# A change to a kernel

A Trainium2 kernel in raw Bass for eight cores. Each change is traced through the code before it is run; then its result is given, and at the end why.

## The inputs

From the reference program:

~~~python
D_MODEL = 1024
BATCH = 1
SEQ = 1024
DEPTH = 1
N_HEADS_A = 16
N_KV_A = 2
HEAD_DIM_A = 64
GROUP_A = N_HEADS_A // N_KV_A
CMP_BLOCK = 32
CMP_STRIDE = 16
CMP_HIDDEN = 128
SEL_BLOCK = 64
SEL_TOPK = 16
WINDOW = 512
Q_BLOCK = 128
N_HEADS_R = 4
KEY_DIM_R = 128
VAL_DIM_R = 256
RET_CHUNK = 128
D_FF = ((8 * D_MODEL + 767) // 768) * 256
ROPE_THETA = 10000.0
EPS = 1e-6
NEG = -1e30
BIG = 1e9
W_Q_A = N_HEADS_A * HEAD_DIM_A
W_KV_A = 3 * 2 * N_KV_A * HEAD_DIM_A
W_G_A = 3 * N_HEADS_A
W_Q_R = N_HEADS_R * KEY_DIM_R
W_K_R = N_HEADS_R * KEY_DIM_R
W_V_R = N_HEADS_R * VAL_DIM_R
W_G_R = N_HEADS_R * VAL_DIM_R
W_MERGE = 2 * D_MODEL
IN_WIDTHS = (W_Q_A, W_KV_A, W_G_A, W_Q_R, W_K_R, W_V_R, W_G_R, W_MERGE)
IN_SPLITS = tuple(int(v) for v in np.cumsum(IN_WIDTHS)[:-1])
N_IN = sum(IN_WIDTHS)
kernel_name = "nsa_retention_gated_hybrid_block"
_drawn_inputs = setup_inputs
def setup_inputs(seed: int = 0) -> dict:
    key = jax.random.key(seed)
    ks = jax.random.split(key, 20)
    f32 = jnp.float32
    L = DEPTH
    nrm = lambda k, shape, s: jax.random.normal(k, shape, f32) * s
    gain = lambda k: 1.0 + 0.1 * jax.random.normal(k, (L, D_MODEL), f32)
    cmp_in = CMP_BLOCK * HEAD_DIM_A
    return {
        "x": jax.random.normal(ks[0], (BATCH, SEQ, D_MODEL), f32),
        "g_pre_mix": gain(ks[1]),
        "w_in": nrm(ks[2], (L, D_MODEL, N_IN), D_MODEL ** -0.5),
        "cmp_pos_k": nrm(ks[3], (L, CMP_BLOCK, HEAD_DIM_A), 0.1),
        "cmp_w1_k": nrm(ks[4], (L, cmp_in, CMP_HIDDEN), cmp_in ** -0.5),
        "cmp_w2_k": nrm(ks[5], (L, CMP_HIDDEN, HEAD_DIM_A), CMP_HIDDEN ** -0.5),
        "cmp_pos_v": nrm(ks[6], (L, CMP_BLOCK, HEAD_DIM_A), 0.1),
        "cmp_w1_v": nrm(ks[7], (L, cmp_in, CMP_HIDDEN), cmp_in ** -0.5),
        "cmp_w2_v": nrm(ks[8], (L, CMP_HIDDEN, HEAD_DIM_A), CMP_HIDDEN ** -0.5),
        "w_branch_a": nrm(ks[9], (L, N_HEADS_A * HEAD_DIM_A, D_MODEL), (N_HEADS_A * HEAD_DIM_A) ** -0.5),
        "w_branch_b": nrm(ks[10], (L, N_HEADS_R * VAL_DIM_R, D_MODEL), (N_HEADS_R * VAL_DIM_R) ** -0.5),
        "w_out": nrm(ks[11], (L, D_MODEL, D_MODEL), D_MODEL ** -0.5),
        "g_post_mix": gain(ks[12]),
        "g_pre_ffn": gain(ks[13]),
        "w_ffn_gate": nrm(ks[14], (L, D_MODEL, D_FF), D_MODEL ** -0.5),
        "w_ffn_up": nrm(ks[15], (L, D_MODEL, D_FF), D_MODEL ** -0.5),
        "w_ffn_down": nrm(ks[16], (L, D_FF, D_MODEL), D_FF ** -0.5),
        "g_post_ffn": gain(ks[17]),
    }
def setup_inputs(seed=0):
    import zlib
    import numpy as np
    out = dict(_drawn_inputs(seed))
    spreads = {}
    factors = {'cmp_pos_k': 8.0}
    for name, (base, spread) in spreads.items():
        noise = np.random.default_rng([zlib.crc32(name.encode()), seed]).standard_normal(out[name].shape)
        drawn = base * np.exp(spread * noise) if base else spread * noise
        out[name] = __import__('jax').numpy.asarray(drawn.astype(out[name].dtype))
    for name, factor in factors.items():
        out[name] = (out[name] * factor).astype(out[name].dtype)
    return out
~~~

## The kernel

This version passes the check below. Parts that the changes do not touch are left out, as marked.

~~~python
from contextlib import ExitStack
import concourse.bass as bass
from concourse import mybir
F32 = mybir.dt.float32
FR = mybir.dt.float32r
ALU = mybir.AluOpType
ACT = mybir.ActivationFunctionType
AX = mybir.AxisListType
P = 128
CORES = 8
S = 1024
D = 1024
KC = D // P
CH = S // P
OWN = CH - 1
WIN0 = OWN - 4
NWIN = CH - WIN0
HALF = 512
DH = 64
KV = 2
HEADS = 16
# ... lines 22 to 27 left out
ATT_SCALE = DH ** -0.5
# ... lines 29 to 31 left out
FILLERS = ("gate",) * 2 + ("merge",) * 4 + ("b",) * 2
# ... lines 33 to 56 left out
N_MASK = 2 * P + DH
C_W2K, C_W2V = C_MASK + N_MASK, C_MASK + N_MASK + P
C_POS = C_W2V + DH
# ... lines 60 to 62 left out
def layer(nc, xt_d, x_d, w_d, const_d, rope_d, pad_d, gain_d, out_d):
    with ExitStack() as ctx:
        def sem(name):
            return ctx.enter_context(nc.semaphore(name))
        def tile(scope, name, shape, dt=F32):
            return scope.enter_context(nc.sbuf_tensor(name, [P, *shape], dt))
        def weight_slots(scope, name, n):
# ... lines 70 to 72 left out
            return [(raw[:, i, :], lo[:, i, :], hi[:, i, :]) for lo in [tile(scope, f"w_lo_{name}", [n, BLOCK], FR)]
                    for hi in [tile(scope, f"w_hi_{name}", [n, BLOCK], FR)] for i in range(n)]
        slots = weight_slots(ctx, "ring", 4)
        const = tile(ctx, "const_table", [N_CONST])
# ... lines 77 to 82 stand in the diff
        ident = const[:, C_ID:C_ID + P]
        scb = ExitStack()
        G = tile(scb, "ret_state_pre", [KC, RH * P])
# ... lines 86 to 88 left out
        wsel, ysum = tile(sck, "sel_weight_T", [2, P]), tile(sck, "att_y_parts", [2 * P])
# ... lines 90 to 95 left out
        wrows = tile(scv, "win_kv_rows", [2, NWIN, P])
# ... lines 97 to 101 left out
        xr = tile(sc1, "x_rows", [2, D])
        xsh = tile(sc1, "x_rows_hi", [D], FR)
        xsl = tile(sc1, "x_rows_lo", [D], FR)
# ... lines 105 to 121 left out
        klw = tile(sc2, "win_k_lo_pad", [KV, NWIN * P], FR)
        kch = tile(sc2, "cmp_k_hi", [KV, DH], FR)
        kcl = tile(sc2, "cmp_k_lo", [KV, DH], FR)
        maskr = tile(sc2, "masks_r", [N_MASK], FR)
        identr = tile(sc2, "ident_r", [P], FR)
        gates = tile(sc2, "gates", [3 * HEADS])
# ... lines 128 to 130 left out
        qrow = tile(sc2b, "q_rows", [D])
        qt = tile(sc2b, "q_rope_part", [HALF])
# ... lines 133 to 143 left out
        sc3 = ExitStack()
        q2 = tile(sc3, "q_hi_lo", [HEADS, P], FR)
        q1 = tile(sc3, "q_hi_one", [4, P], FR)
        Pw = tile(sc3, "probs_win_cmp", [3, NWIN * P + DH])
# ... lines 148 to 156 stand in the diff
        sco = ExitStack()
        vS = tile(sco, "sel_v_hi_lo", [CH, KV, P], FR)
        vW = tile(sco, "win_v_hi_lo", [NWIN, KV, P], FR)
# ... lines 160 to 163 left out
        glog = tile(scg, "ret_gate", [D])
# ... lines 165 to 168 left out
        gain = tile(sc4, "gain_rows", [3, D])
        tile(sc4, "left_free", [768])
        tile(sc4, "gates_and_branches_in_place", [4 * D])
        slots += weight_slots(sc4, "last", 2)
        sc4a = ExitStack()
        tb = tile(sc4a, "branch_b_gated", [D])
        mix = tile(sc4a, "mix", [D])
# ... lines 176 to 180 left out
        xown = tile(sc4, "x_own", [D])
        xg = tile(sc4, "x_own_gained", [D])
# ... lines 183 to 198 left out
        def split_of(b):
            _, lo, hi = slots[SLOT[b]]
# ... lines 201 to 216 left out
        def split_act(act, b):
# ... lines 218 to 220 left out
            nc.scalar.activation(split_of(b)[0], raw_of(b), ACT.Copy).then_inc(block_hi, 1)
        def half_split_act(act, b, half):
# ... lines 223 to 225 left out
            done = nc.scalar.activation(split_of(b)[0][:, at], raw_of(b)[:, at], ACT.Copy)
            if half == 1:
                done.then_inc(block_hi, 1)
# ... lines 229 to 231 left out
        def wait_hi(engine, b):
            if b in DVE_HI:
                engine.wait_ge(block_hi_dve, DVE_HI.index(b) + 1)
            else:
                engine.wait_ge(block_hi, sum(e not in DVE_HI for e in range(b + 1)))
        def split_pool(pool, b):
            wait_hi(pool, b)
            hi, lo = split_of(b)
            nc.gpsimd.tensor_tensor(lo, raw_of(b), hi.bitcast(F32), ALU.subtract).then_inc(block_lo_pool, 1)
        def half_split_pool(pool, b, half):
# ... lines 242 to 244 left out
            hi, lo = split_of(b)
            done = nc.gpsimd.tensor_tensor(lo[:, at], raw_of(b)[:, at], hi[:, at].bitcast(F32), ALU.subtract)
            if half == 1:
                done.then_inc(block_lo_pool, 1)
# ... lines 249 to 253 left out
        def split_dve(dve, b):
            wait_hi(dve, b)
            hi, lo = split_of(b)
            nc.vector.tensor_tensor(lo, raw_of(b), hi.bitcast(F32), ALU.subtract).then_inc(block_lo, 1)
# ... lines 258 to 261 left out
        def project_pe(pe, out, xh, xl, b, n, per, k0=0, k1=KC, wait=True, count=True):
            for k in range(k0, k1):
# ... lines 264 to 268 left out
                hi, lo = split_of(blk)
                at = slice(r * n, (r + 1) * n)
                mm = matmul3(out, xh[:, k, :], xl[:, k, :], hi[:, at], lo[:, at], k == 0, k == KC - 1)
                if count and r == per - 1:
                    mm.then_inc(multiplied, 1)
            return mm
        xt_loaded, xr_loaded = [sem(f"x_T_loaded{i}") for i in range(2)], [sem(f"x_rows_loaded{i}") for i in range(2)]
# ... lines 276 to 281 stand in the diff
        kp_hi, kp_lo, xs_hi, xs_lo = sem("ret_k_hi"), sem("ret_k_lo"), sem("x_rows_hi"), sem("x_rows_lo")
        g_done, g_added = sem("ret_pre_done"), sem("ret_pre_added")
        def x_of(c):
            return (xh0, xl0) if c % 2 == 0 else (xh1, xl1)
        XH, XL = x_of(OWN)
        def key_rows(c):
            return kodd[:] if c % 2 == OWN % 2 else kev[:]
        def state_pe(pe, c):
            pe.wait_ge(kp_lo, c + 1)
            pe.wait_ge(xs_lo, c + 1)
            for f in range(KC):
# ... lines 293 to 295 left out
                at = slice(f * P, (f + 1) * P)
                matmul3(ps[:, 5 + i % 3, :], xsh[:, at], xsl[:, at], kph[:, c % 2, :], kpl[:, c % 2, :],
                        True, True).then_inc(g_done, 1)
        def stage1_pe(pe):
            for c in range(CH):
# ... lines 301 to 304 left out
                if c == 0:
                    project_pe(pe, ps[:, 0, :], xh, xl, B_KV, HALF, 4, 0, 4, count=False)
                    pe.wait_ge(x_lo, x_n(0))
                project_pe(pe, ps[:, c % 2, :], xh, xl, B_KV, HALF, 4, 0 if c else 4, wait=c == 0, count=False).then_inc(kv_done, 1)
                if c >= 2:
                    pe.wait_ge(kr_out, RH * (c - 1))
                project_pe(pe, ps[:, 3 + c % 2, :], xh, xl, B_KR, HALF, 4, wait=c == 0, count=False).then_inc(kr_done, 1)
# ... lines 312 to 322 left out
        def x_hi_act(act, c, first=False):
# ... lines 324 to 329 left out
            nc.scalar.activation(x_of(c)[0][:, k], xt[:, c % 2, k], ACT.Copy).then_inc(x_hi, 1)
# ... lines 331 to 347 left out
        def stage1_act(act):
# ... lines 349 to 361 left out
            for c in range(CH):
# ... lines 363 to 367 left out
                for dst, at in ((vs, 2 * P), (vcr, 3 * P), (rows, 0)):
                    w = 2 * P if dst is rows else P
                    done = nc.scalar.activation(dst[:, c, :], ps[:, c % 2, at:at + w], ACT.Copy, scale=rstd[:, c:c + 1])
                done.then_inc(kv_out, 1)
# ... lines 372 to 379 left out
                for h in range(RH):
                    at = slice(h * P, (h + 1) * P)
                    nc.scalar.activation(key_rows(c)[:, at], ps[:, 3 + c % 2, at], ACT.Copy,
                                         scale=kscale[:, c, h:h + 1]).then_inc(kr_out, 1)
                if c >= WIN0:
                    act.wait_ge(kw_done, c - WIN0 + 1)
                    nc.scalar.activation(wrows[:, :, c - WIN0, :], ps[:, 2, 0:2 * P].rearrange("p (a n) -> p a n", a=2), ACT.Copy,
                                         scale=rstd[:, c:c + 1]).then_inc(kw_out, 1)
# ... lines 388 to 395 left out
        def x_lo_dve(dve, c, first=False):
# ... lines 397 to 399 left out
            nc.vector.tensor_tensor(xl[:, k], xt[:, c % 2, k], xh[:, k].bitcast(F32), ALU.subtract).then_inc(x_lo, 1)
        def x_mean_dve(dve, c):
            col = slice(c, c + 1)
            dve.wait_ge(x_sq, c + 1)
            nc.vector.tensor_scalar(ms[:, col], ss[:, col], 1.0 / D, EPS, ALU.mult, ALU.add).then_inc(x_ms, 1)
        def x_scale_dve(dve, c):
            col = slice(c, c + 1)
            dve.wait_ge(x_rms, c + 1)
            nc.vector.reciprocal(rstd[:, col], rms[:, col]).then_inc(x_rstd, 1)
            dve.wait_ge(x_rstd, c + 1)
            decay = const[:, C_DK + RH * c:C_DK + RH * (c + 1)]
            if c < OWN:
                nc.vector.tensor_scalar(kscale[:, c, :], decay, rstd[:, col], rstd[:, col], ALU.mult, ALU.mult)\
# ... lines 413 to 418 stand in the diff
                dve.wait_ge(g_done, i + 1)
                g = const[:, C_GT + f:C_GT + f + 1]
                if c == 0:
                    nc.vector.tensor_scalar(G[:, f, :], ps[:, 5 + i % 3, :], g, None, ALU.mult).then_inc(g_added, 1)
                else:
                    dve.wait_ge(g_added, i - KC + 1)
                    nc.vector.scalar_tensor_tensor(out=G[:, f, :], in0=ps[:, 5 + i % 3, :], scalar=g, in1=G[:, f, :],
                                                   op0=ALU.mult, op1=ALU.add).then_inc(g_added, 1)
        def keys_lo_dve(dve, c):
            dve.wait_ge(kp_hi, c + 1)
            nc.vector.tensor_tensor(kpl[:, c % 2, :], key_rows(c), kph[:, c % 2, :].bitcast(F32), ALU.subtract).then_inc(kp_lo, 1)
        def rows_lo_dve(dve, c):
            dve.wait_ge(xs_hi, c + 1)
            nc.vector.tensor_tensor(xsl[:], xr[:, c % 2, :], xsh[:].bitcast(F32), ALU.subtract).then_inc(xs_lo, 1)
        def stage1_dve(dve):
            def first_block(at, hi_done, lo_done):
                dve.wait_ge(hi_done, 1)
                hi, lo = split_of(0)
                nc.vector.tensor_tensor(lo[:, at], raw_of(0)[:, at], hi[:, at].bitcast(F32), ALU.subtract).then_inc(lo_done, 1)
            dve.wait_ge(gains_loaded, 16)
            x_lo_dve(dve, 0, first=True)
            first_block(slice(0, BLOCK // 2), first_hi, first_lo)
            x_lo_dve(dve, 0)
            first_block(slice(BLOCK // 2, BLOCK), block_hi, block_lo)
# ... lines 443 to 465 left out
        def rope_pool(pool, x, part, table, heads, half, done):
# ... lines 467 to 471 left out
            tt(p4[:, :, 0, :], x4[:, :, 1, :], of(2), ALU.mult).then_inc(rope_step, 1)
# ... lines 473 to 534 left out
        qa_out, gate_out, qr_out = sem("q_out"), sem("gate_out"), sem("ret_q_out")
# ... lines 536 to 547 left out
        rs_own = rstd[:, OWN:OWN + 1]
# ... lines 549 to 576 left out
        def mlp_pe(pe, t):
# ... lines 578 to 583 left out
            src = (kcs, vcs)[t]
# ... lines 585 to 606 left out
        Q_BANKS, CMP_BANK = (2, 0), 1
# ... lines 608 to 669 left out
        def turned_keys_act(act, i):
            hi, _, at, w = turned_keys(i)
            act.wait_ge(t_done, i + 1)
            for v in range(KV):
                half = slice(64 * v, 64 * v + 64)
                done = nc.scalar.activation(hi[half, v, at], ps[half, t_bank(i), 0:w], ACT.Copy)
            done.then_inc(t_act, 1)
        def turned_keys_dve(dve, i):
            hi, lo, at, w = turned_keys(i)
            dve.wait_ge(t_act, i + 1)
            for v in range(KV):
                half = slice(64 * v, 64 * v + 64)
                done = nc.vector.tensor_tensor(lo[0:64, v, at], ps[half, t_bank(i), 0:w], hi[half, v, at].bitcast(F32),
                                               ALU.subtract)
            done.then_inc(t_dve, 1)
# ... lines 685 to 687 left out
        def turned_cmp_act(act, i):
            dst, at = turned_cmp(i)
            act.wait_ge(t_done, i + 1)
            nc.scalar.activation(dst[0:64, 0, at], ps[0:64, t_bank(i), :], ACT.Copy).then_inc(t_act, 1)
# ... lines 692 to 695 left out
        def state_split_act(act, h):
# ... lines 697 to 700 left out
            nc.scalar.activation(GH[:], G[:, :, h * P:(h + 1) * P], ACT.Copy).then_inc(gs_hi, 1)
        def state_split_dve(dve, h):
            dve.wait_ge(gs_hi, h + 1)
            nc.vector.tensor_tensor(GL[:], G[:, :, h * P:(h + 1) * P], GH[:].bitcast(F32), ALU.subtract).then_inc(gs_lo, 1)
        def value_out_act(act, h):
# ... lines 706 to 708 left out
            nc.scalar.activation(vo[:, h % 2, :], ps[:, vr_bank(h), 0:DV], ACT.Copy, scale=rs_own).then_inc(vo_out, 1)
# ... lines 710 to 712 left out
        def hidden_act(act, t):
            act.wait_ge(cmp_mlp, t + 1)
            nc.scalar.activation(hb[:, t:t + 1], hidden_of(t)[:, 0, NCMP + 1:NCMP + 2], ACT.Copy).then_inc(cmp_hb, 1)
            act.wait_ge(cmp_hb, t + 1)
            nc.scalar.activation(hid[:, t, :].rearrange("p (v n) -> p v n", v=KV), hidden_of(t)[:, :, 0:NCMP], ACT.Gelu_apprx_tanh, bias=hb[:, t:t + 1])\
                .then_inc(cmp_hid, 1)
        def o_out_act(act, h):
            act.wait_ge(o_done, h + 1)
            nc.scalar.activation(ret[:, h, :], ps[:, O_BANKS[h], 0:DV], ACT.Copy).then_inc(o_out, 1)
        def stage2_act(act):
            for b in range(B_QA + 1, B_GATE + 1):
                split_act(act, b)
            turned_keys_act(act, T_KS0)
# ... lines 726 to 735 stand in the diff
            turned_cmp_act(act, T_VC1)
            split_act(act, B_VR)
            act.wait_ge(multiplied, n_mult(B_GATE))
            nc.scalar.activation(gates[:], ps[:, 2, 0:48], ACT.Copy, scale=rs_own).then_inc(gate_out, 1)
# ... lines 740 to 742 left out
            for h in range(RH):
                at = slice(h * P, (h + 1) * P)
                nc.scalar.activation(qrr[:, at], ps[:, 3, at], ACT.Copy, scale=qscale[:, h:h + 1]).then_inc(qr_out, 1)
# ... lines 746 to 749 left out
            nc.scalar.activation(kT[:, 0:256], ps[:, t_bank(T_K), 0:256], ACT.Copy).then_inc(t_act, 1)
# ... lines 751 to 757 left out
            nc.scalar.activation(qdT[:, 0:256], ps[:, t_bank(T_Q), 0:256], ACT.Copy).then_inc(t_act, 1)
# ... lines 759 to 764 left out
            nc.scalar.activation(gates[:], gates[:], ACT.Exp, scale=-1.0).then_inc(g_exp, 1)
# ... lines 766 to 769 left out
            nc.scalar.activation(kch[:, :, 0:NCMP], ps[:, CMP_BANK, 0:KV * NCMP].rearrange("p (v n) -> p v n", v=KV), ACT.Copy)\
                .then_inc(cmp_out, 1)
            nc.scalar.activation(vC[0:NCMP, :, 0:DH], ps[0:NCMP, CMP_BANK, 256:256 + P].rearrange("p (v n) -> p v n", v=KV),
                                 ACT.Copy).then_inc(cmp_out, 1)
# ... lines 774 to 784 left out
        def turned_q_act(act, g):
            act.wait_ge(tq_done, g + 1)
# ... lines 787 to 796 stand in the diff
                src = ps[64 * a:64 * a + 64, Q_BANKS[g], :].rearrange("p (h n) -> p h n", h=4)
                done = nc.vector.tensor_tensor(q2[64:128, 8 * g + a:8 * g + 8:2, :], src,
                                               q2[0:64, 8 * g + a:8 * g + 8:2, :].bitcast(F32), ALU.subtract)
            done.then_inc(q_lo, 1)
# ... lines 801 to 803 left out
        def stage2_dve(dve):
# ... lines 805 to 814 left out
            nc.vector.tensor_scalar(qscale[:], const[:, C_DQ:C_DQ + RH], rs_own, None, ALU.mult).then_inc(q_scale, 1)
# ... lines 816 to 818 left out
            for t, x in enumerate((kcs, vcs)):
                for v in range(KV):
                    done = nc.vector.tensor_copy(x[:, v, S:S + 32:2], const[:, C_POS + 16 * t:C_POS + 16 * (t + 1)])
                done.then_inc(cmp_pos, 1)
# ... lines 823 to 839 left out
            nc.vector.tensor_tensor(im[:], ps[:, INNER_BANK, :], const[:, C_DEC:C_DEC + RH * P], ALU.mult).then_inc(im_out, 1)
# ... lines 841 to 849 left out
            dve.wait_ge(cmp_mlp, 2)
            nc.vector.memset(q1[64:128].bitcast(F32), 0.0).then_inc(q_zero, 1)
# ... lines 852 to 858 stand in the diff
            nc.vector.reciprocal(gates[:], gates[:]).then_inc(g_inv, 1)
            dve.wait_ge(g_inv, 1)
            nc.vector.tensor_scalar(gates[:, 0:48:3], gates[:, 0:48:3], const[:, C_VALID:C_VALID + 1], None, ALU.mult)\
# ... lines 862 to 865 left out
            nc.vector.tensor_tensor(kcl[0:64, :, 0:NCMP], ps[0:64, CMP_BANK, 0:KV * NCMP].rearrange("p (v n) -> p v n", v=KV),
                                    kch[0:64, :, 0:NCMP].bitcast(F32), ALU.subtract).then_inc(cmp_lo, 1)
            nc.vector.tensor_tensor(vC[0:NCMP, :, DH:P], ps[0:NCMP, CMP_BANK, 256:256 + P].rearrange("p (v n) -> p v n", v=KV),
                                    vC[0:NCMP, :, 0:DH].bitcast(F32), ALU.subtract).then_inc(cmp_lo, 1)
# ... lines 870 to 879 left out
        def norm_stats_dve(dve):
# ... lines 881 to 884 left out
            nc.vector.tensor_scalar(lnv[:, 0, :], mv[:, :, 1], EPS, None, ALU.add).then_inc(ln_ve, 1)
        def norm_dve(dve, h):
            if h == 0:
                dve.wait_ge(ln_std, 1)
                nc.vector.reciprocal(lnv[:, 2, :], lnv[:, 1, :]).then_inc(ln_rs, 1)
                dve.wait_ge(ln_rs, 1)
            nc.vector.tensor_scalar(ret[:, h, :], ret[:, h, :], mv[:, h, 0:1], lnv[:, 2, h:h + 1],
                                    ALU.subtract, ALU.mult).then_inc(ret_ln, 1)
        def norm_pool(pool):
# ... lines 894 to 896 left out
            nc.gpsimd.tensor_tensor(flat, flat, glog[:], ALU.mult).then_inc(r_y, 1)
        def stage2_pool(pool):
            split_pool(pool, B_QA + 2)
            pool.wait_ge(qa_out, 1)
            rope_pool(pool, qrow[:, 0:HALF], qt[:], const[:, C_ROPEA:C_ROPEA + 96], 8, 32, q_roped)
            for t, (i, x) in enumerate(((T_KC1, kcs), (T_VC1, vcs))):
# ... lines 903 to 912 left out
            pool.wait_ge(qa_out, 2)
            rope_pool(pool, qrow[:, HALF:D], qt[:], const[:, C_ROPEA:C_ROPEA + 96], 8, 32, q_roped)
# ... lines 915 to 919 left out
            for v in range(KV):
                there, here = slice(64 * (1 - v), 64 * (1 - v) + 64), slice(64 * v, 64 * v + 64)
                for x in (kk, kkw):
                    pool.dma_start(x[there, v, :], x[here, v, :]).then_inc(keys_twice, 16)
            for n, (x, v) in enumerate(((vs[:], vS), (wrows[:, 1], vW))):
                x = x.rearrange("p c (v d) -> p c v d", v=KV)
                nc.gpsimd.tensor_copy(v[:, :, :, 0:DH], x).then_inc(v_hi, 1)
# ... lines 927 to 937 stand in the diff
        q_zero, q_one = sem("q_zeros_set"), sem("q_ones_set")
        BR = {"cmp": 0, "sel": 1, "win": 2}
        GROUPS = [[("sel", kb) for kb in range(4)], [("sel", kb) for kb in range(4, 8)],
                  [("win", kb) for kb in range(4)], [("win", 4), ("cmp", 5)]]
        STEPS = 4 * HEADS
        O_BANK, F_BANK, T_BANK = 6, 7, 4
        def step(s):
            return 2 * (s // 8) + s % 2, s % 8 // 2
        def turned_by(p, part):
            return 8 * (p // 2) + 4 * part + 3 + p % 2
# ... lines 948 to 963 left out
        def scores_pe(pe, p, part):
# ... lines 965 to 972 left out
            if part == 0:
                pe.wait_ge(q_set, p + 1)
            if p >= 1:
                pe.wait_ge(att_exp, 3 * p - 2 if part == 0 else 3 * p)
            if part == 0:
                keys(ps[:, 0, :], kk[:, kv, 0:HALF], klo[:, kv, 0:HALF], [])
                keys(ps[:, 1, :], kk[:, kv, HALF:S], klo[:, kv, HALF:S], [(3 * P, P, diag)]).then_inc(att_s, 1)
            else:
# ... lines 981 to 984 left out
                nc.tensor.matmul(ps[:, 3, P:P + DH], q1[0:64, p % 4, :], kcl[0:64, kv, :], start=False, stop=True)\
                    .then_inc(att_s, 1)
        def probs_pe(pe, s):
            p, g = step(s)
            pe.wait_ge(*((att_exp, 3 * p + 1) if g < 2 else (att_p, p + 1)))
# ... lines 990 to 998 left out
        def pv_pe(pe, u):
            pair, g = divmod(u, 4)
# ... lines 1001 to 1014 left out
        def fill_pe(pe, m0, m1):
            for m in range(m0, m1):
# ... lines 1017 to 1023 left out
                hi, lo = turned[0] if FILLERS[j] == "b" else (XH, XL)
# ... lines 1025 to 1048 left out
        def probs_act(act, s):
# ... lines 1050 to 1054 left out
            if g == 3:
                if s >= 8:
                    act.wait_ge(y_sum, 2 * (s // 8) - 1)
                nc.scalar.activation(wsel[:, s % 2, :], ps[:, T_BANK + s % 2, 2 * P:3 * P], ACT.Copy).then_inc(w_sel, 1)
            nc.scalar.activation(pth[u % 2][:, s % 2, 0:w], ps[:, T_BANK + s % 2, 0:w], ACT.Copy).then_inc(pt_hi, 1)
        def probs_dve(dve, s):
# ... lines 1061 to 1063 left out
            nc.vector.tensor_tensor(ptl[u % 2][:, s % 2, 0:w], ps[:, T_BANK + s % 2, 0:w],
                                    pth[u % 2][:, s % 2, 0:w].bitcast(F32), ALU.subtract).then_inc(pt_lo, 1)
        def two_banks(b):
            return ps[:, b:b + 2, :].rearrange("p a n -> p (a n)")
# ... lines 1068 to 1080 stand in the diff
                exp("win", Pw[:, p % 3, 0:NWIN * P], two_banks(2)[:, 0:NWIN * P])
                exp("cmp", Pw[:, p % 3, NWIN * P:NWIN * P + DH], ps[:, 3, P:P + DH])
        def fill_act(act, j):
            act.wait_ge(multiplied, n_mult(B_FILL + 2 * j + 1))
            if FILLERS[j] == "b":
                dst, scale = ret[:].rearrange("p h e -> p (h e)"), 1.0
            else:
# ... lines 1088 to 1122 stand in the diff
                    if s - 1 == FILLED_AT[j]:
                        fill_act(act, j)
# ... lines 1125 to 1133 stand in the diff
                    nc.scalar.activation(lnv[:, 1, :], lnv[:, 0, :], ACT.Sqrt).then_inc(ln_std, 1)
                    act.wait_ge(fill_out, 2)
                    nc.scalar.activation(glog[:], glog[:], ACT.Silu).then_inc(r_silu, 1)
# ... lines 1137 to 1145 left out
            act.wait_ge(fill_out, N_FILL)
            nc.scalar.activation(mlog[:], mlog[:], ACT.Sigmoid).then_inc(m_sig, 1)
        def max_dve(dve, p, part):
# ... lines 1149 to 1176 stand in the diff
                done = nc.gpsimd.tensor_tensor(x, x, w, ALU.mult)
            done.then_inc(att_p, 1)
        def stage3_pool(pool):
            split_pool(pool, B_FILL + 1)
            for p in range(2):
# ... lines 1182 to 1189 stand in the diff
                    if s in (SPLIT_AT[b], SPLIT_AT[b] + 1):
                        half_split_pool(pool, b, s - SPLIT_AT[b])
        def stage3_dve(dve):
            for s in range(STEPS):
                if s % 2 == 1 and s >= 3 and s - 2 + 8 <= STEPS:
                    weights_dve(dve, *next_part(s - 3))
                probs_dve(dve, s)
                if s % 2 == 0 and s + 8 < STEPS:
                    max_dve(dve, *next_part(s))
# ... lines 1199 to 1212 stand in the diff
                if s in range(2, 2 + RH):
                    stats_dve(dve, s - 2)
                if s == 2 + RH:
                    norm_stats_dve(dve)
# ... lines 1217 to 1224 stand in the diff
        o_gain, o_nrm, x_mid, h_row = sem("o_gained"), sem("o_normed"), sem("x_mid_done"), sem("h_rows")
        sqrt_ready, x_gained = sem("sqrt_ready"), sem("x_own_gained")
        h_sq, h_ms, h_rms, h_rs = sem("h_sq"), sem("h_ms"), sem("h_rms"), sem("h_rstd")
# ... lines 1228 to 1231 left out
        def rows_pe(pe, i, src):
            if i >= 1:
                pe.wait_ge(tr_lo, i)
            for j in range(4):
                mm = nc.tensor.transpose(ps[:, ROW_BANKS[i], j * P:(j + 1) * P],
                                         src[:, (4 * (i % 2) + j) * P:(4 * (i % 2) + j + 1) * P], ident)
# ... lines 1238 to 1242 left out
        TURNED = {"mix": (0, 2), "h": (1, 4)}
        def turned_of(i):
            hi, lo = turned[1 if i >= 4 else 0]
            at = (slice(None), slice(4 * (i % 2), 4 * (i % 2) + 4), slice(None))
            return hi[at], lo[at], ps[:, ROW_BANKS[i], :].rearrange("p (k n) -> p k n", k=4)
        def rows_act(act, i):
            hi, _, bank = turned_of(i)
            act.wait_ge(tr, i + 1)
            nc.scalar.activation(hi, bank, ACT.Copy).then_inc(tr_hi, 1)
        def rows_dve(dve, i):
            hi, lo, bank = turned_of(i)
            dve.wait_ge(tr_hi, i + 1)
            nc.vector.tensor_tensor(lo, bank, hi.bitcast(F32), ALU.subtract).then_inc(tr_lo, 1)
        def rows_project_pe(pe, which, b, bank, half, k0=0, k1=4):
            if which == "att":
                pe.wait_ge(att_y, HEADS // 4 * (half + 1))
                hi, lo = turned[1]
            else:
                pe.wait_ge(tr_lo, TURNED[which][1] + half + 1)
                hi, lo = turned[TURNED[which][0]]
# ... lines 1263 to 1267 left out
        def ffn_down_pe(pe, j):
# ... lines 1269 to 1273 left out
            hi, lo = split_of(b)
# ... lines 1275 to 1289 left out
        def stage4_pe(pe):
            def turn_rows(i, done, src):
                pe.wait_ge(done, i % 2 + 1)
                rows_pe(pe, i, src)
            pe.wait_ge(att_exp, 3 * HEADS)
# ... lines 1295 to 1312 left out
            for j in range(2, FCH):
                if j >= 3:
                    pe.wait_ge(f_hid, j - 2)
                for half in range(2):
                    rows_project_pe(pe, "h", GATE_UP[j][half], gate_up_bank(j), half)
# ... lines 1318 to 1324 left out
        def sq_act(act, src, col, junk, done):
            nc.scalar.activation(junk, src, ACT.Square, accum_out=tot[:, col:col + 1]).then_inc(done, 1)
# ... lines 1327 to 1331 left out
            return range(until(j - 1) if j else B_FFN + 6, until(j))
        def stage4_act(act):
# ... lines 1334 to 1340 stand in the diff
            rows_act(act, 2)
            splits(range(B_WO + 2, B_FFN))
            rows_act(act, 3)
            splits(range(B_FFN, B_FFN + 2))
            for g in range(2):
                act.wait_ge(multiplied, n_mult(B_WO + 2 + g))
                sq_act(act, ps[:, 6 + g, :], g, junk4[:, g * HALF:(g + 1) * HALF], o_sq)
# ... lines 1348 to 1359 left out
            for j in range(FCH):
# ... lines 1361 to 1366 left out
                nc.scalar.activation(sg[:, j % 2, :], ps[:, gate_up_bank(j), 0:256], ACT.Silu, scale=tot[:, 9:10]).then_inc(f_silu, 1)
# ... lines 1368 to 1378 left out
        def hidden_hi_act(act, j):
# ... lines 1380 to 1382 left out
            nc.scalar.activation(hth[:, j % 2, :], ps[:, hidden_bank(j), 0:256], ACT.Copy).then_inc(f_hi, 1)
        def hidden_lo_dve(dve, j):
            dve.wait_ge(f_hi, j + 1)
            nc.vector.tensor_tensor(htl[:, j % 2, :], ps[:, hidden_bank(j), 0:256], hth[:, j % 2, :].bitcast(F32),
                                    ALU.subtract).then_inc(f_lo, 1)
        def rows_mean_dve(dve, c, sq, add, m):
            dve.wait_ge(sq, 2)
            nc.vector.tensor_tensor(tot[:, c + 2:c + 3], tot[:, c:c + 1], tot[:, c + 1:c + 2], ALU.add).then_inc(add, 1)
            dve.wait_ge(add, 1)
            nc.vector.tensor_scalar(tot[:, c + 3:c + 4], tot[:, c + 2:c + 3], 1.0 / D, EPS, ALU.mult, ALU.add).then_inc(m, 1)
# ... lines 1393 to 1396 left out
        def stage4_dve(dve):
# ... lines 1398 to 1401 left out
            def half(g):
# ... lines 1403 to 1512 left out
def kernel(**inputs):
# ... lines 1514 to 1545 left out
        at = slice(256 * j, 256 * (j + 1))
# ... lines 1547 to 1555 left out
    def rope(pos, d):
        half = d // 2
# ... lines 1558 to 1579 left out
    for core in range(CORES):
# ... lines 1581 to 1608 left out
~~~

## The check

Each version is built for the chip and then run in the instruction-level simulator with its race detector on. The run must end, and the outputs must be finite and agree with the reference within bounds. A version can fail by a data race, a semaphore race, a deadlock, NaN or inf, wrong values, a read of memory that it has not written, or a refusal by the build. The simulator fills memory that was never written with NaN and refuses most reads of bytes that still belong to an earlier tile.

## Change 1, to the kernel above

~~~diff
--- before.py
+++ after.py
@@ -77,6 +77,7 @@
         ss, ms, rms, rstd = (tile(ctx, n, [CH]) for n in ("sum_sq", "mean_sq", "rms", "rstd"))
         kscale = tile(ctx, "key_scale", [CH, RH])
         qscale = tile(ctx, "query_scale", [RH])
+        aqscale = tile(ctx, "att_query_scale", [1])
         tot = tile(ctx, "row_stats", [16])
         bst, mv, lnv = tile(ctx, "ret_bn", [RH, 6]), tile(ctx, "ret_mean_var", [RH, 2]), tile(ctx, "ret_ln", [3, RH])
         ps = ctx.enter_context(nc.psum_tensor("ps", [P, 8, HALF], F32))
@@ -148,9 +149,9 @@
         Ps = tile(sc3, "probs_sel", [3, S])
         pth.append(tile(sc3, "probs_T_hi_odd", [2, HALF], FR))
         ptl = [tile(sc3, f"probs_T_lo_{i}", [2, HALF], FR) for i in ("even", "odd")]
-        mx, nm, ls, lm, li = (tile(sc3, n, [2, 3]) for n in ("row_max", "neg_max", "row_sum", "row_sum_held", "row_sum_inv"))
+        nm, ls, li = (tile(sc3, n, [2, 3]) for n in ("neg_max", "row_sum", "row_sum_inv"))
         rg = tile(sc3, "row_weight", [4, 3])
-        ylo, yT = tile(sc3, "att_y_lo_part", [2 * P]), tile(sc3, "att_y_T", [P])
+        ya, yb, yT = (tile(sc3, n, [P]) for n in ("att_y_near", "att_y_far", "att_y_T"))
         sc3.close()
         sc2.close()
         scv.close()
@@ -276,6 +277,7 @@
         x_first_loaded = sem("x_T_first_half_loaded")
         x_gain, x_hi, x_lo = sem("x_gained"), sem("x_hi"), sem("x_lo")
         x_sq, x_ms, x_rms, x_rstd, x_ks = sem("x_sq"), sem("x_ms"), sem("x_rms"), sem("x_rstd"), sem("x_key_scale")
+        aq_scale = sem("att_query_scale")
         kv_out, kr_out, kw_out = sem("kv_out"), sem("kr_out"), sem("kw_out")
         kv_roped, kr_roped, kw_roped = sem("kv_roped"), sem("kr_roped"), sem("kw_roped")
         rope_step = sem("rope_step")
@@ -413,6 +415,7 @@
                     .then_inc(x_ks, 1)
             else:
                 nc.vector.tensor_scalar(kscale[:, c, :], decay, rstd[:, col], None, ALU.mult).then_inc(x_ks, 1)
+                nc.vector.tensor_scalar(aqscale[:], rstd[:, col], ATT_SCALE, None, ALU.mult).then_inc(aq_scale, 1)
         def state_dve(dve, c):
             for f in range(KC):
                 i = KC * c + f
@@ -726,10 +729,11 @@
             turned_cmp_act(act, T_KC0)
             turned_cmp_act(act, T_VC0)
             act.wait_ge(multiplied, n_mult(B_QA + 1))
-            nc.scalar.activation(qrow[:, 0:HALF], ps[:, 0, :], ACT.Copy, scale=rs_own).then_inc(qa_out, 1)
+            act.wait_ge(aq_scale, 1)
+            nc.scalar.activation(qrow[:, 0:HALF], ps[:, 0, :], ACT.Copy, scale=aqscale[:]).then_inc(qa_out, 1)
             split_act(act, B_QR)
             act.wait_ge(multiplied, n_mult(B_QA + 3))
-            nc.scalar.activation(qrow[:, HALF:D], ps[:, 1, :], ACT.Copy, scale=rs_own).then_inc(qa_out, 1)
+            nc.scalar.activation(qrow[:, HALF:D], ps[:, 1, :], ACT.Copy, scale=aqscale[:]).then_inc(qa_out, 1)
             split_act(act, B_QR + 1)
             turned_keys_act(act, T_KS1)
             turned_cmp_act(act, T_KC1)
@@ -787,10 +791,10 @@
             for a in range(2):
                 src = ps[64 * a:64 * a + 64, Q_BANKS[g], :].rearrange("p (h n) -> p h n", h=4)
                 nc.scalar.activation(q2[0:64, 8 * g + a:8 * g + 8:2, :], src, ACT.Copy).then_inc(q_hi, 1)
-        def query_dve(dve, p):
+        def query(engine, ops, p):
             if p >= 4:
-                dve.wait_ge(att_s, 2 * (p - 4) + 2)
-            nc.vector.tensor_copy(q1[0:64, p % 4, :], q2[0:64, p, :].bitcast(F32)).then_inc(q_set, 1)
+                engine.wait_ge(att_s, 2 * (p - 4) + 2)
+            ops.tensor_copy(q1[0:64, p % 4, :], q2[0:64, p, :].bitcast(F32)).then_inc(q_set, 1)
         def turned_q_dve(dve, g):
             dve.wait_ge(q_hi, 2 * g + 2)
             for a in range(2):
@@ -852,7 +856,7 @@
             dve.wait_ge(q_zero, 1)
             nc.vector.memset(q1[64:65].bitcast(F32), 1.0).then_inc(q_one, 1)
             for p in range(4):
-                query_dve(dve, p)
+                query(dve, nc.vector, p)
             dve.wait_ge(g_exp, 1)
             nc.vector.tensor_scalar(gates[:], gates[:], 1.0, None, ALU.add).then_inc(g_one, 1)
             dve.wait_ge(g_one, 1)
@@ -927,11 +931,11 @@
                 pool.wait_ge(v_hi, n + 1)
                 nc.gpsimd.tensor_tensor(v[:, :, :, DH:P], x, v[:, :, :, 0:DH].bitcast(F32), ALU.subtract).then_inc(v_lo, 1)
         tq_done, q_hi, q_lo, q_set = sem("q_turned"), sem("q_hi"), sem("q_lo"), sem("q_rows_set")
-        att_s, att_mx, att_nm, att_exp = sem("att_scores"), sem("att_max"), sem("att_neg_max"), sem("att_exp")
+        att_s, att_nm, att_exp = sem("att_scores"), sem("att_neg_max"), sem("att_exp")
         att_c, att_w, att_p = sem("att_weight_steps"), sem("att_weights"), sem("att_probs_weighted")
         att_t, pt_hi, pt_lo = sem("att_turned"), sem("probs_T_hi"), sem("probs_T_lo")
         w_sel, y_sum = sem("sel_weight_T"), sem("att_y_parts")
-        y_lo, y_T, y_hi, att_y = sem("att_y_lo_part"), sem("att_y_T"), sem("att_y_T_hi"), sem("att_y_T_lo")
+        y_T, y_hi, att_y = sem("att_y_T"), sem("att_y_T_hi"), sem("att_y_T_lo")
         v_hi, v_lo = sem("v_hi"), sem("v_lo")
         g_exp, g_one, g_inv, g_ok = sem("gate_exp"), sem("gate_one"), sem("gate_sigmoid"), sem("gate_valid")
         fill_out, r_silu, r_y = sem("fill_out"), sem("ret_silu"), sem("ret_y_done")
@@ -1068,13 +1072,13 @@
         def exp_act(act, p, part):
             def exp(kind, out, src):
                 b = BR[kind]
-                nc.scalar.activation(out, src, ACT.Exp, bias=nm[:, p % 2, b:b + 1], scale=ATT_SCALE,
+                act.wait_ge(att_nm, 3 * p + {"sel": 1, "win": 2, "cmp": 3}[kind])
+                nc.scalar.activation(out, src, ACT.Exp, bias=nm[:, p % 2, b:b + 1],
                                      accum_out=ls[:, p % 2, b:b + 1]).then_inc(att_exp, 1)
-            act.wait_ge(att_nm, 2 * p + part + 1)
             if p >= 3:
                 act.wait_ge(att_t, turned_by(p - 3, part))
             if p >= 2:
-                act.wait_ge(att_w, 2 * p - 3 + part)
+                act.wait_ge(att_w, 3 * (p - 2) + (1 if part == 0 else 3))
             if part == 0:
                 exp("sel", Ps[:, p % 3, :], two_banks(0))
             else:
@@ -1088,35 +1092,33 @@
                 dst, scale = (glog if FILLERS[j] == "gate" else mlog)[:], rs_own
             at = j - FILLERS.index(FILLERS[j])
             nc.scalar.activation(dst[:, at * HALF:(at + 1) * HALF], ps[:, F_BANK, :], ACT.Copy, scale=scale).then_inc(fill_out, 1)
-        def pair_act(act, pair):
-            act.wait_ge(y_sum, 2 * pair + 2)
-            if pair >= 1:
-                act.wait_ge(y_T, pair)
-            nc.scalar.activation(ylo[0:64, :], ysum[64:128, :], ACT.Copy).then_inc(y_lo, 1)
         def pair_hi_act(act, pair):
             act.wait_ge(y_T, pair + 1)
             nc.scalar.activation(turned[1][0][:, pair, :], yT[:], ACT.Copy).then_inc(y_hi, 1)
         def pair_sum_dve(dve, pair):
             dve.wait_ge(pv_done, 4 * pair + 4)
             dve.wait_ge(w_sel, 2 * pair + 2)
-            if pair >= 1:
-                dve.wait_ge(y_T, pair)
             nc.vector.tensor_tensor(ysum[:], ps[:, O_BANK, 2 * P:4 * P], wsel[:].rearrange("p a n -> p (a n)"), ALU.mult)\
                 .then_inc(y_sum, 1)
             dve.wait_ge(y_sum, 2 * pair + 1)
-            nc.vector.tensor_tensor(ysum[:], ps[:, O_BANK, 0:2 * P], ysum[:], ALU.add).then_inc(y_sum, 1)
-        def pair_dve(dve, pair):
-            dve.wait_ge(y_lo, pair + 1)
             if pair >= 1:
-                dve.wait_ge(y_hi, pair)
+                dve.wait_ge(y_T, pair)
             for a in range(2):
-                at = slice(a * P, (a + 1) * P)
-                done = nc.vector.tensor_tensor(yT[64 * a:64 * a + 64, :], ysum[0:64, at], ylo[0:64, at], ALU.add)
-            done.then_inc(y_T, 1)
-        def pair_lo_dve(dve, pair):
-            dve.wait_ge(y_hi, pair + 1)
+                here, at = slice(64 * a, 64 * a + 64), slice(a * P, (a + 1) * P)
+                for part, out in ((a, ya), (1 - a, yb)):
+                    half = slice(64 * part, 64 * part + 64)
+                    done = nc.vector.tensor_tensor(out[here, :], ps[half, O_BANK, at], ysum[half, at], ALU.add)
+            done.then_inc(y_sum, 1)
+        def pair_add(engine, ops, pair):
+            engine.wait_ge(y_sum, 2 * pair + 2)
+            if pair >= 1:
+                engine.wait_ge(y_hi, pair)
+                engine.wait_ge(att_y, pair)
+            ops.tensor_tensor(yT[:], ya[:], yb[:], ALU.add).then_inc(y_T, 1)
+        def pair_lo(engine, ops, pair):
+            engine.wait_ge(y_hi, pair + 1)
             hi, lo = turned[1]
-            nc.vector.tensor_tensor(lo[:, pair, :], yT[:], hi[:, pair, :].bitcast(F32), ALU.subtract).then_inc(att_y, 1)
+            ops.tensor_tensor(lo[:, pair, :], yT[:], hi[:, pair, :].bitcast(F32), ALU.subtract).then_inc(att_y, 1)
         def stage3_act(act):
             for s in range(STEPS):
                 for j in range(N_FILL):
@@ -1125,9 +1127,7 @@
                 probs_act(act, s)
                 if s % 2 == 1 and s + 8 <= STEPS:
                     exp_act(act, *next_part(s - 1))
-                if s % 8 == 2 and s >= 8:
-                    pair_act(act, s // 8 - 1)
-                if s % 8 == 3 and s >= 8:
+                if s % 8 == 5 and s >= 8:
                     pair_hi_act(act, s // 8 - 1)
                 if s == NORM_AT:
                     act.wait_ge(ln_ve, 1)
@@ -1149,28 +1149,24 @@
             i = p % 2
             dve.wait_ge(att_s, 2 * p + part + 1)
             if part == 0:
-                nc.vector.reduce_max(mx[:, i, 1:2], two_banks(0), AX.X).then_inc(att_mx, 1)
-                dve.wait_ge(att_mx, 3 * p + 1)
-                nc.vector.tensor_scalar(nm[:, i, 1:2], mx[:, i, 1:2], -ATT_SCALE, None, ALU.mult).then_inc(att_nm, 1)
+                nc.vector.reduce_max(nm[:, i, 1:2], two_banks(0), AX.X, negate=True).then_inc(att_nm, 1)
             else:
-                nc.vector.reduce_max(mx[:, i, 2:3], two_banks(2)[:, 0:NWIN * P], AX.X).then_inc(att_mx, 1)
-                nc.vector.reduce_max(mx[:, i, 0:1], ps[:, 3, P:P + DH], AX.X).then_inc(att_mx, 1)
-                dve.wait_ge(att_mx, 3 * p + 3)
-                nc.vector.tensor_scalar(nm[:, i, 0:3:2], mx[:, i, 0:3:2], -ATT_SCALE, None, ALU.mult).then_inc(att_nm, 1)
+                nc.vector.reduce_max(nm[:, i, 2:3], two_banks(2)[:, 0:NWIN * P], AX.X, negate=True).then_inc(att_nm, 1)
+                nc.vector.reduce_max(nm[:, i, 0:1], ps[:, 3, P:P + DH], AX.X, negate=True).then_inc(att_nm, 1)
         def weights_dve(dve, p, part):
-            i, b = p % 2, slice(1, 2) if part == 0 else slice(0, 3, 2)
-            n = 2 * (2 * p + part)
-            g = gates[:, 3 * p + 1:3 * p + 2] if part == 0 else gates[:, 3 * p:3 * p + 3:2]
-            dve.wait_ge(att_exp, 3 * p + (1 if part == 0 else 3))
-            nc.vector.tensor_scalar(lm[:, i, b], ls[:, i, b], 1e-30, None, ALU.max).then_inc(att_c, 1)
-            dve.wait_ge(att_c, n + 1)
-            nc.vector.reciprocal(li[:, i, b], lm[:, i, b]).then_inc(att_c, 1)
-            dve.wait_ge(att_c, n + 2)
+            i = p % 2
+            branches = (1,) if part == 0 else (2, 0)
+            for n, b in enumerate(branches):
+                dve.wait_ge(att_exp, 3 * p + 1 + part + n)
+                nc.vector.reciprocal(li[:, i, b:b + 1], ls[:, i, b:b + 1]).then_inc(att_c, 1)
             if p >= 4:
                 dve.wait_ge(att_t, turned_by(p - 4, 1))
-            nc.vector.tensor_tensor(rg[:, p % 4, b], li[:, i, b], g, ALU.mult).then_inc(att_w, 1)
+            for n, b in enumerate(branches):
+                dve.wait_ge(att_c, 3 * p + 1 + part + n)
+                nc.vector.tensor_scalar(rg[:, p % 4, b:b + 1], li[:, i, b:b + 1], 1e30, gates[:, 3 * p + b:3 * p + b + 1],
+                                        ALU.min, ALU.mult).then_inc(att_w, 1)
         def weigh_pool(pool, p):
-            pool.wait_ge(att_w, 2 * p + 2)
+            pool.wait_ge(att_w, 3 * p + 3)
             for kind, at in (("win", slice(0, NWIN * P)), ("cmp", slice(NWIN * P, NWIN * P + DH))):
                 x = Pw[:, p % 3, at]
                 w = rg[:, p % 4, BR[kind]:BR[kind] + 1].to_broadcast([P, at.stop - at.start])
@@ -1182,8 +1178,14 @@
                 split_pool(pool, B_FILL + 2 + p)
                 weigh_pool(pool, p)
             for s in range(STEPS):
+                if s % 4 == 1 and s // 4 + 4 < HEADS:
+                    query(pool, nc.gpsimd, s // 4 + 4)
+                if s % 8 == 3 and s >= 8:
+                    pair_add(pool, nc.gpsimd, s // 8 - 1)
                 if s % 4 == 3 and s + 6 < STEPS:
                     weigh_pool(pool, next_part(s - 1)[0])
+                if s % 8 == 6 and s >= 8:
+                    pair_lo(pool, nc.gpsimd, s // 8 - 1)
                 if s == NORM_AT + RH:
                     norm_pool(pool)
                 for b in SPLIT_AT:
@@ -1199,14 +1201,8 @@
                 for b in DVE_HI:
                     if s == SPLIT_AT[b] - 1:
                         hi_dve(dve, b)
-                if s % 4 == 1 and s // 4 + 4 < HEADS:
-                    query_dve(dve, s // 4 + 4)
                 if s % 8 == 1 and s >= 8:
                     pair_sum_dve(dve, s // 8 - 1)
-                if s % 8 == 2 and s >= 8:
-                    pair_dve(dve, s // 8 - 1)
-                if s % 8 == 3 and s >= 8:
-                    pair_lo_dve(dve, s // 8 - 1)
                 for i in range(2):
                     if s - 1 == TURN_AT[i]:
                         rows_dve(dve, i)
@@ -1217,8 +1213,8 @@
                 if s in range(NORM_AT + 1, NORM_AT + 1 + RH):
                     norm_dve(dve, s - NORM_AT - 1)
             pair_sum_dve(dve, HEADS // 2 - 1)
-            pair_dve(dve, HEADS // 2 - 1)
-            pair_lo_dve(dve, HEADS // 2 - 1)
+            pair_add(dve, nc.vector, HEADS // 2 - 1)
+            pair_lo(dve, nc.vector, HEADS // 2 - 1)
         tr, tr_hi, tr_lo = sem("rows_turned"), sem("rows_T_hi"), sem("rows_T_lo")
         m_sig, b_out, a_out, mixed = sem("merge_sigmoid"), sem("branch_b_out"), sem("branch_a_out"), sem("mixed")
         o_sq, o_sum, o_ms, o_rms, o_rs = sem("o_sq"), sem("o_sum"), sem("o_ms"), sem("o_rms"), sem("o_rstd")
@@ -1334,7 +1330,6 @@
             def splits(blocks):
                 for b in blocks:
                     split_act(act, b)
-            pair_act(act, HEADS // 2 - 1)
             pair_hi_act(act, HEADS // 2 - 1)
             splits(range(ATT_SPLITS.stop, B_WO + 2))
             sqrt_ready_act(act)
~~~

### Trace

1. The hunks in the diff's order.
- `aqscale`: a new [P,1] tile in `ctx`.
- sc3: `mx`, `lm` and `ylo` go; `ya` and `yb` ([P] each) come; `nm`, `ls`, `li`, `rg`, `yT` stay.
- Semaphore `aq_scale` is new.
- `x_scale_dve`, last chunk: writes `aqscale` and increments `aq_scale`.
- `stage2_act`: `qrow` is scaled by `aqscale`.
- `query_dve` becomes `query(engine, ops, p)`: heads 0..3 on DVE, 4..15 on Pool.
- `att_mx` and `y_lo` go.
- `exp_act`: scale 1, one `att_nm` wait per exponential, new `att_w` numbers.
- `pair_act` goes; `pair_sum_dve`, `pair_add` and `pair_lo` are rearranged over DVE and Pool.
- `max_dve` writes `nm` with `negate=True`; `weights_dve` goes branch by branch; `weigh_pool` waits `3 * p + 3`.
- The step tables of ACT, Pool and DVE and the tail follow these.

2. Space and names. sc3 loses 48 bytes of small tiles and 1024 of `ylo`, and gains 1024 in `ya` and `yb`; `ctx` gains one float. There are two semaphores fewer and one more. No fault here. The overlays of sc4 on sc3 are in left-out lines; the last life of `ya`/`yb` ends with the last pair, as that of `ylo` did.

3. Is `aqscale` written before it is read? DVE waits `x_rstd, c + 1` before reading `rstd[:, col]`, and the write sits in the branch for c = OWN = 7. ACT does `act.wait_ge(aq_scale, 1)` before its first read; the second read follows on the same engine. A [P,1] scale on Copy has the form of `rs_own`. Closed by that wait.

4. Values of the scaling. `qrow` now holds q/8, and rope is linear. 1/8 is a power of two, so the hi and lo parts scale exactly. The exponential is exp(s/8 - max(s/8)) either way. Does the mask keep its force? It is added in the scores and no longer divided by 8, so a negative mask only becomes stronger. A fully masked row has its maximum at the mask, giving exp(0) = 1. `reduce_max(..., negate=True)` yields minus the maximum, which is the bias needed; the maxima and the exponentials read the same ranges.

5. Dropping the floor on the sum. Each branch contains its own maximum, so each sum is at least about 1 and the reciprocal is finite. `ALU.min` with 1e30 then changes nothing, and `ALU.mult` applies the gate. An immediate beside a [P,1] scalar is legal: the Trainium skill's page on DVE scalar operands says an immediate is fp32 whatever the other scalar's dtype.

6. Counts of `att_nm`, `att_exp`, `att_c` and `att_w`, now three each per head.
- p = 0: maxima sel 1, win 2, cmp 3; the exp waits are 1, 2, 3. `weights_dve` part 0 waits `att_exp` 1 and `att_c` 1. Part 1 takes b = 2 at 2 and b = 0 at 3, the ACT order win, cmp.
- p = 5: `att_nm` 16, 17, 18; exp part 0 waits `att_w` 3*3+1 = 10, which is head 3's sel, and part 1 waits 12. These release `ls[1]` and, through them, `li[1]`.
- p = 15: weights end at 48, and `weigh_pool` waits 48.
All agree.

7. May DVE overwrite `nm[p % 2]` while the exponential of p-2 still reads it? `max_dve` waits `att_s`, and PE issued those scores after `att_exp` 3p-2 (part 0) or 3p (part 1). Both exceed 3(p-2)+3 = 3p-3, so all three reads are over. `rg[p % 4]` still waits for `turned_by(p - 4, 1)`. Closed.

8. `q_set` now has two producers. Could Pool's head 4 satisfy PE's wait for head 1, 2 or 3? Its own wait, `att_s` >= 2, names head 0's scores. And before step 0 Pool ran `weigh_pool(pool, 1)`, which waits `att_w` >= 6. Those increments come from DVE weights that use the finished gates, and the gate work follows the four `query(dve, nc.vector, p)` calls. The Trainium skill's PSUM page gives VectorE a strict FIFO queue, so `q_set` is already 4 when Pool adds the fifth. PE's wait of 5 then needs Pool. Closed.

9. Head 4+k on Pool at step 4k+1: the slot q1[k % 4] was last read by the scores of head k, and the wait is `att_s` 2k+2. Pool's previous weigh covered head k+1, so that wait is already met and cannot block. The last is s = 45, head 15, wait 24. The source q2[0:64, p] was written by ACT; the old DVE copy had no own `q_hi` wait and relied on `turned_q_dve` ahead of it. On Pool the `att_w` waits reach back through DVE's queue: for head 8 at s = 17, `weigh_pool` of head 5 waited 18, from DVE step 17. The call of `turned_q_dve(1)` is left out. Pool touches only SBUF here, and a Pool copy into an FR tile is already a form of this kernel (`nc.gpsimd.tensor_copy(v[...], x)`).

10. The pair sum. For a = 0, `ya[0:64]` takes part 0 and `yb[0:64]` takes part 1, columns 0:128; for a = 1, `ya[64:128]` takes part 1 and `yb[64:128]` part 0, columns 128:256. `ya + yb` is the former sum of two halves. Each add has one PSUM and one SBUF input, both starting at the same partition, so there is no two-PSUM operand and no SBUF quadrant pair.

11. `ysum` lost its `y_T` wait before the first write. Who reads it? Only the four adds of the same function on DVE now; what orders the next product after them is its own `pv_done` wait together with the wait in `pv_pe`. The product is read after `dve.wait_ge(y_sum, 2 * pair + 1)`. `ya` and `yb` are overwritten only after `y_T >= pair`, Pool's finished add. `y_sum` still gains two per pair, the second on the last of four in-order adds, so ACT's wait `2 * (s // 8) - 1` keeps its meaning. The O_BANK wait in `pv_pe` is left out.

12. `yT`: Pool writes pair m after `y_hi >= m` and `att_y >= m`, so both readers of the old row are finished. `pair_lo` waits `y_hi` m+1, itself after `y_T` m+1, so Pool's own earlier write is also complete across its cores. Pair 0: add at Pool 11, hi at ACT 13, lo at Pool 14. Pair 6: 59, 61, 62.

13. The tail. DVE's `pair_sum_dve(7)` waits `y_T` 7 from Pool step 59. DVE's `pair_add` waits `y_sum` 16, `y_hi` 7 and `att_y` 7, so Pool's seventh `att_y` precedes DVE's eighth, and likewise for `y_T`. ACT's `pair_hi_act(7)` opens stage 4 and releases `pair_lo`. PE's waits `att_y` 4 and 8 name single increments.

14. Can Pool's new waits close a cycle? At s = 8m+3 `pair_add` needs DVE step 8m+1, while the weigh right after it, which runs for m up to 6, already needs DVE step 8m+5 (weights of `next_part(8m+2)`). `pair_lo` at 8m+6 needs ACT 8m+5, which needs Pool's add at 8m+3 and PE turns of head 2m+1, weighed at Pool 8m-1. Head 2m+2's part-1 turns come at 8m+12. The half splits behind `pair_lo` depend on `SPLIT_AT`, which is left out; nothing printed closes a loop.

15. Weighing: no printed line gives a fault. The riskiest access is Pool's `query`, with `q_set` shared by two engines, closed by `weigh_pool(pool, 1)` waiting `att_w` 6. Remaining doubt lies in the left-out overlays, `SPLIT_AT` and waits. The forecast is a pass.

Verdict before the run: it passes the check (chance of passing: 82 in 100).

### Result

The version failed with a data race.

~~~text
PsumBankConflict: PSUM bank conflict (core 0): Activation READ(ps) and the earlier DVE READ(ps) both use PSUM bank 3, partitions 0-31, and nothing orders them: the earlier instruction is DVE instruction #174 and engine Activation is only synchronized with DVE instructions through #173.
Prior Instruction I-5003 : DVE TensorReduce out=[dt.float32@neg_max_set:[[6, 128], [1, 1]]] in=[dt.float32@ps_set+1664:[[4096, 128], [1, 64]]] op=AluOpType.max axis=AxisListType.X negate=True  update:S[att_neg_max]++1
Current Instruction I-4023 : ACT Activation wait:S[att_neg_max]>=2 out=[dt.float32@probs_win_cmp_set:[[2112, 128], [1, 640]], dt.float32@row_sum_set+2:[[6, 128], [1, 1]]] in=[dt.float32@ps_set+1024:[[4096, 128], [1, 640]], dt.float32@neg_max_set+2:[[6, 128], [1, 1]], 1, 0] func=ActivationFunctionType.Exp  update:S[att_exp]++1
~~~

## Trying a fix

The ACT exponential in the message is head 0's win one. It reads 640 columns of `ps` from 1024, so bank 2 and bank 3 up to column 1663, and waits `att_nm` >= 2. DVE #174 is the cmp maximum, 64 columns from 1664, also in bank 3; its increment is the third. A count of 2 proves only the win maximum, DVE #173. The two reads use disjoint columns, yet two engines may not read one bank and quadrant unordered. Change 1's `"win": 2` in `exp_act` set this off: formerly `att_nm` rose once after both part 1 maxima. The repair must hold the win exponential until the cmp maximum is done, in every head: count 3p+3. The sel maximum stands alone on banks 0 and 1, so its count 3p+1 stays. Changing the wait keeps the per-branch maxima and counts; moving the cmp scores would touch much more.

~~~diff
--- before.py
+++ after.py
@@ -1073,5 +1073,5 @@
             def exp(kind, out, src):
                 b = BR[kind]
-                act.wait_ge(att_nm, 3 * p + {"sel": 1, "win": 2, "cmp": 3}[kind])
+                act.wait_ge(att_nm, 3 * p + {"sel": 1, "win": 3, "cmp": 3}[kind])
                 nc.scalar.activation(out, src, ACT.Exp, bias=nm[:, p % 2, b:b + 1],
                                      accum_out=ls[:, p % 2, b:b + 1]).then_inc(att_exp, 1)
~~~

Count 3p+3 covers both part 1 maxima before ACT touches banks 2 and 3, and PE's `att_exp` waits keep the next head's scores, hence its maxima, behind these exponentials. DVE issues the two maxima back to back with no wait on ACT between them, so no cycle arises. No count or space changes. The remaining risk is a second fault hidden by the early stop, in the left-out waits on `O_BANK`, the overlays or Pool's moved work. Chance of passing: 83 in 100.

The patched version passed the check.

The run confirms the cause and the one-number patch; the patched version was not run on a chip. The patch cures the fault. It gives up the overlap of the win exponential with the cmp maximum, keeping separate increments. The forecast's "keep the next head's scores, hence its maxima, behind these exponentials" holds for part 1. The next head's part 0 waits only for `att_exp` 3p+1, harmless on banks 0 and 1.

## Why change 1 failed

The rule that decides goes by bank × quadrant, two reads included, and stands in the message and on the PSUM page of the Trainium skill. Before the change, one release of `att_nm` behind `dve.wait_ge(att_mx, 3 * p + 3)` protected these reads.

A run on a chip can go wrong if the two overlap: the page measured a VectorE read with a ScalarE read raising `PSUM_COLLISION`, with mostly wrong data for colliding readers.

The trace in hindsight. Step 6 is where the fault was passed over. It ran `att_nm` by hand, "p = 0: maxima sel 1, win 2, cmp 3; the exp waits are 1, 2, 3", and ended with "All agree". Agreement of counts shows that each exponential has its own bias; it does not show that the engines stay apart in PSUM, and no step asked that for these reads. Step 4 looked at the operands, "the maxima and the exponentials read the same ranges", without placing them in banks.

The printed code was enough: NWIN × P = 640 exceeds HALF = 512 by 128, so the win range ends in bank 3, where the cmp range begins. The order that the single release of `att_nm` after both part 1 maxima gave was the protection, and no step asked what splitting the release let through. The patched version has that order again, through a higher count.

Step 7 holds for reuse of `nm` but tests only heads p and p-2. Step 15's "no printed line gives a fault" is therefore false, and it ranked Pool's `query` as riskiest, which was not the access that failed.

To carry over. When a change replaces one signal after several PSUM accesses by a signal after each, map every access, read or write, on both engines to its bank and 32-partition quadrant. Then check that the earlier release does not let one engine into a bank and quadrant that the other may still be accessing, even at other columns.
